# A change to a kernel

A Trainium2 kernel in Tile. Each change is traced through the code before it is run; then its result is given, and at the end why.

## The inputs

From the reference program:

~~~python
D_MODEL = 1024
BATCH = 1
SEQ = 256
DEPTH = 1
HEAD_DIM = 64
D_MIX = D_MODEL
MOBA_HEADS = (D_MIX // 2) // HEAD_DIM
NSA_HEADS = (D_MIX // 2) // HEAD_DIM
NSA_KV_GROUPS = 2
MOBA_BLOCK = 256
MOBA_TOPK = 3
MOBA_QCHUNK = 32
NSA_CMP_LEN = 32
NSA_CMP_STRIDE = 16
NSA_CMP_HIDDEN = 256
NSA_SLC_BLOCK = 64
NSA_SLC_TOPN = 16
NSA_WINDOW = 512
NSA_QCHUNK = 64
NSA_N_GATES = 3
REL_BUCKETS = 32
REL_MAX_EXACT = REL_BUCKETS // 2
REL_MAX_DIST = 128
N_BIAS_HEADS = MOBA_HEADS + NSA_HEADS
D_FF = 2816
RMS_EPS = 1e-6
PROJ_SIZES = (MOBA_HEADS * HEAD_DIM,) * 3 + (NSA_HEADS * HEAD_DIM,) + (NSA_KV_GROUPS * HEAD_DIM,) * 6 + (NSA_HEADS * NSA_N_GATES,)
D_IN_PROJ = sum(PROJ_SIZES)
PROJ_SPLITS = tuple(int(s) for s in np.cumsum(PROJ_SIZES)[:-1])
MIX_WIDTH = D_MODEL
PLE_DIM = 256
DA_WIDTH = MIX_WIDTH // 2
DA_HEADS = 4
DA_V_DIM = DA_WIDTH // DA_HEADS
DA_HEAD_DIM = DA_V_DIM // 2
ROT_DIM = DA_HEAD_DIM // 4
ROPE_THETA = 500000.0
Q_BLOCK = 128
HG_HEADS = 4
CHUNK = 64
def setup_inputs(seed=0):
    out = dict(first_inputs(seed))
    for name, value in second_inputs(seed + 1).items():
        if name != "x":
            out[name + "_2"] = value
    return out
def setup_inputs(seed=0):
    import zlib
    import numpy as np
    out = dict(_drawn_inputs(seed))
    spreads = {}
    factors = {'cmp_pos_k': 3.38,
     'lam_q1_2': 6.765,
     'lam_k1_2': 5.739,
     'lam_q2_2': 174.272,
     'hg_lb_gamma_2': 3.766,
     'hg_norm_g_2': 2.847,
     'ffn_conv_b_2': 6.377,
     'norm_ple_g_2': 21.254,
     'lam_k2_2': 64.0,
     'da_subln_g_2': 3.359,
     'norm_ffn_g_2': 2.862}
    for name, (base, spread) in spreads.items():
        noise = np.random.default_rng([zlib.crc32(name.encode()), seed]).standard_normal(out[name].shape)
        drawn = base * np.exp(spread * noise) if base else spread * noise
        out[name] = jnp.asarray(drawn.astype(out[name].dtype))
    for name, factor in factors.items():
        out[name] = (out[name] * factor).astype(out[name].dtype)
    return out
~~~

## The kernel

This version passes the check below. Parts that the changes do not touch are left out, as marked.

~~~python
import math
import numpy as np
import concourse.bacc as bacc
import concourse.bass as bass
import concourse.tile as tile
from concourse import mybir
from concourse.bass_utils import run_bass_kernel_spmd
F32 = mybir.dt.float32
F32R = mybir.dt.float32r
I32 = mybir.dt.int32
U8 = mybir.dt.uint8
AF = mybir.ActivationFunctionType
ALU = mybir.AluOpType
AX = mybir.AxisListType
PSUM = bass.MemoryType.PSUM
DRAM = bass.MemoryType.DRAM
P = 128
S = 256
D = 1024
KD = D // P
DFF = 2816
KF = DFF // P
NEG = -1e30
# ... lines 24 to 30 stand in the diff
NG, NS, NT, NO = 4, 2, 1, 1
RM = 33
LEVELS = (1, 2, 4, 8, 16, 32, 64)
GAINS = ["norm_ffn1", "norm_mix", "norm_ffn2", "norm_final", "norm_mix_g_2", "norm_ffn_g_2", "norm_ple_g_2",
         "final_norm_g_2"]
C_GAIN = 0
C_CW = C_GAIN + 8 * len(GAINS)
C_CB = C_CW + 3 * KF
C_GAMMA = C_CB + KF
C_POS = C_GAMMA + 16
C_END = C_POS + 32
R_LAM = 0
R_SUB = 256
R_HGN = 384
R_FREQ = 512
R_END = 520
def _pieces(w):
    k, n = w.shape
    return np.ascontiguousarray(w.reshape(k // P, P, n // 256, 256).transpose(1, 2, 0, 3)).reshape(P, -1)
def _kt(w):
    k, n = w.shape
    return np.ascontiguousarray(w.reshape(k // P, P, n).transpose(1, 0, 2)).reshape(P, -1)
def _col(v):
    return np.asarray(v).reshape(-1, P).T
def _bucket(d):
    n = np.maximum(d, 0)
    nf = np.maximum(n, 1).astype(np.float32)
    large = 16 + (np.log(nf / np.float32(16)) / np.float32(math.log(8.0)) * np.float32(16)).astype(np.int32)
    return np.where(n < 16, n, np.minimum(large, 31))
def _onehot(d):
    r = np.where(d >= 0, _bucket(d), 32)
    return (np.arange(33)[:, None] == r[None, :]).astype(np.float32)
def _constants():
    ident = np.eye(P, dtype=np.float32)
# ... lines 65 to 72 left out
    vmask = ((rgn[:, None] % 32) // 16 == np.arange(P)[None, :] // 64).astype(np.float32)
    return {
        "c_ident": np.concatenate([ident, vmask], 1),
# ... lines 76 to 78 left out
def _layout(inp):
# ... lines 80 to 84 left out
    for n in ("w_ffn1_gate", "w_ffn1_up", "w_ffn1_down", "w_ffn2_gate", "w_ffn2_up", "w_ffn2_down",
              "w_ffn_gate_2", "w_ffn_up_2", "w_ffn_down_2", "w_in_2", "w_out_2", "w_ple_2", "w_ple_gate_2",
              "cmp_w1_k", "cmp_w1_v"):
        a[n] = _pieces(one(n))
    w = one("w_in")
    qb = w[:, 1536:2048].reshape(D, 2, 4, 64).transpose(0, 2, 1, 3).reshape(D, 512)
    a["w_in"] = _pieces(np.concatenate(
        [w[:, 2048:2304], w[:, 2304:2432], w[:, 2560:2688], w[:, 2432:2560], w[:, 2688:2816], qb, w[:, :1536]], 1))
    a["w_in_g"] = _kt(w[:, 2816:2840])
    wo = one("w_out")
    a["w_out"] = _pieces(np.concatenate(
# ... lines 96 to 100 left out
    cols.append(one("ffn_conv_w_2").reshape(3, KF, P).transpose(2, 1, 0).reshape(P, -1))
    cols.append(_col(one("ffn_conv_b_2")))
    cols.append(g["hg_lb_gamma_2"].reshape(2, 2, 4, P).transpose(3, 0, 1, 2).reshape(P, 16))
    for n in ("cmp_pos_k", "cmp_pos_v"):
        cols.append(one(n).reshape(16, P).T)
    a["cols"] = np.concatenate(cols, 1)
    freq = np.float32(500000.0) ** (-np.arange(8, dtype=np.float32) / np.float32(8))
    a["rows"] = np.concatenate([one(n) for n in ("lam_q1_2", "lam_k1_2", "lam_q2_2", "lam_k2_2", "da_subln_g_2",
# ... lines 109 to 112 left out
class Net:
    def __init__(self, tc, I, out, tap=None):
        self.tc, self.nc, self.I, self.out = tc, tc.nc, I, out
        self.tap = tap or (lambda name, ap: None)
        self.npiece = 0
        self.lanes = {}
        self.busy = False
        self.share = SHARE[0]
    def weave(self, lane, *gens):
        self.lanes.setdefault(lane, [1, []])[1].extend(gens)
    def tick(self):
        for lane in self.lanes.values():
            lane[0] -= 1
            if lane[0] <= 0 and lane[1]:
                self.advance(lane)
    def advance(self, lane):
        while lane[1]:
            w = next(lane[1][0], None)
            if w is not None:
                lane[0] = w
                return
            lane[1].pop(0)
    def finish(self, *names):
        for n in names:
            while self.lanes[n][1]:
                self.advance(self.lanes[n])
    def t2(self, name, dt=F32, cols=512):
        return self.p_t2.tile([P, cols], dt, tag="t2", name=name)
# ... lines 141 to 144 left out
    def pa(self, name, tag="s"):
        bufs = {"s": NS, "t": NT, "o": NO}[tag]
        return self.p_ps.tile([P, 512], F32, tag=tag, name=name, bufs=bufs)
    def piece(self, name, off, n=2048, parts=1):
# ... lines 149 to 155 left out
        def split(a, b):
            nc.scalar.copy(hi[:, a:b], raw[:, a:b])
# ... lines 158 to 178 left out
    def gemm_b(self, W, X, name, kt=KD, mid=None):
        ps = self.pg(name)
        for k in range(kt):
            if k == 5 and mid:
                next(mid)
            for m in range(2):
                self.mm3(ps[:, m * S:(m + 1) * S], W, X, m * P, k, k, k == 0 and m == 0, k == kt - 1 and m == 1)
            self.tick()
        return ps
    def gemm_a(self, W, X, name, kt=KD):
# ... lines 189 to 192 left out
        for k in range(kt):
            for tt in range(2):
                o = ps[:, tt * S:(tt + 1) * S]
                ts = slice(tt * P, (tt + 1) * P)
# ... lines 197 to 199 left out
            self.tick()
# ... lines 201 to 214 left out
    def sq_add(self, acc, xpair):
# ... lines 216 to 218 left out
        if acc is None:
# ... lines 220 to 223 left out
    def sum_col(self, acc):
        pn = self.pa("pn", "t")
        acc = acc if isinstance(acc, list) else [acc]
# ... lines 227 to 243 left out
    def bcast_ps(self, rc):
        nc = self.nc
        pb = self.pa("pb", "t")
        dg = self.p_w.tile([P, 2, P], F32, tag="dg", name="dg", bufs=1)
        nc.vector.tensor_mul(dg, self.ident[:, None, :].to_broadcast([P, 2, P]),
                             rc[:, :, None].to_broadcast([P, 2, P]))
        nc.tensor.matmul(pb[:, 0:S], lhsT=self.ones, rhs=dg.rearrange("p a b -> p (a b)"), start=True, stop=True)
        return pb
    def bcast(self, rc, name):
# ... lines 253 to 255 left out
        nc.scalar.copy(rb.rearrange("p (a b) -> p a b", a=2), pb[:, None, 0:S].to_broadcast([P, 2, S]))
        return rb
    def norm(self, acc):
        rc = self.rsqrt(self.mean_col(acc(), "ms"), 2, "rc")
        yield
        yield rc, self.bcast(rc, "rb")
# ... lines 262 to 273 left out
    def setup_late(self):
# ... lines 275 to 279 left out
        self.ident, self.vmask = cid[:, 0:P], cid[:, P:256]
    def setup_rest(self):
# ... lines 282 to 284 left out
        self.rows = p.tile([P, R_END], F32, name="rows")
        ld(out=self.rows, in_=bass.AP(tensor=I["rows"].tensor, offset=I["rows"].offset, ap=[[0, P], [1, R_END]]))
        self.level = p.tile([P, len(LEVELS), 2, P], U8, name="level")
        self.w2 = p.tile([P, 2, 2, 64], F32, name="w2")
        ld(out=self.w2, in_=I["cmp_w2"].rearrange("p (e j c) -> p e j c", e=2, j=2))
        self.wg = p.tile([P, KD * 24], F32, name="wg")
        ld(out=self.wg, in_=I["w_in_g"])
    def setup_bias(self):
# ... lines 293 to 305 left out
        ps = self.pa("pbias")
# ... lines 307 to 310 left out
        for i in range(2):
            ps = self.pa("pbias")
# ... lines 313 to 317 left out
    def load_bias(self, pair):
        t = self.t2("toep")
        d = self.d1
        self.nc.sync.dma_start(out=t.rearrange("p (h c) -> p h c", h=2), in_=bass.AP(
            tensor=d.tensor, offset=d.offset + pair * 1024, ap=[[1, P], [512, 2], [1, S]]))
        return t
    def setup_rope(self):
# ... lines 325 to 331 left out
        for tt in range(2):
            nc.vector.tensor_scalar_mul(ang[:, tt * 8:(tt + 1) * 8], self.rows[:, R_FREQ:R_FREQ + 8], pf[:, tt:tt + 1])
# ... lines 334 to 338 left out
        for shift in (0.25, 0.0):
# ... lines 340 to 353 left out
            self.rope.append(s)
    def setup_small(self):
# ... lines 356 to 358 left out
        lam = self.rows[:, R_LAM:R_LAM + 256].rearrange("p (a b c) -> p a b c", a=2, b=2)
# ... lines 360 to 388 left out
        nc.vector.tensor_scalar_mul(self.subg, self.rows[:, R_SUB:R_SUB + P], 1.0 - (0.8 - 0.6))
    def ffn(self, X, stat, wg, wu, wd, alpha, done, conv=False, first=None, aside=None):
# ... lines 391 to 395 left out
        def finish(c, pg, pu):
# ... lines 397 to 401 left out
            nc.scalar.activation(sg, t, AF.Gelu if conv else AF.Silu)
# ... lines 403 to 407 left out
            nc.scalar.copy(a, h)
            nc.gpsimd.tensor_sub(b, h, a.bitcast(F32))
            hh.append(a.rearrange("p (k t) -> p k t", k=2))
            hl.append(b.rearrange("p (k t) -> p k t", k=2))
        wait = []
        for c in range(KF // 2):
# ... lines 414 to 416 left out
            for k in range(KD):
                if c * KD + k == late:
                    next(stat)
                if c * KD + k == late + LATE:
                    rb = next(stat)[1]
# ... lines 422 to 427 left out
            if rb is None:
                wait.append((c, pg, pu))
# ... lines 430 to 433 left out
        for mp in range(4):
# ... lines 435 to 443 left out
            done(mp, ps, alpha)
    def conv(self, a, c):
        nc = self.nc
        o = self.t2("fc")
        for m in range(2):
# ... lines 449 to 451 left out
            nc.scalar.activation(om, am, AF.Identity, bias=self.cols[:, C_CB + j:C_CB + j + 1], scale=w(1))
# ... lines 453 to 457 left out
    def residual(self, gain):
        nc = self.nc
        def done(mp, ps, alpha):
            if mp == 0:
                done.X, done.acc = self.next_in(), None
            xp = self.x[:, 2 * mp:2 * mp + 2, :]
            xf = xp.rearrange("p a b -> p (a b)")
            if alpha == 1.0:
                nc.vector.tensor_add(xf, ps, xf)
            else:
                nc.vector.scalar_tensor_tensor(xf, in0=ps, scalar=alpha, in1=xf, op0=ALU.mult, op1=ALU.add)
            for j in range(2):
                self.put_in(done.X, 2 * mp + j, xp[:, j, :], gain)
            done.acc = self.sq_add(done.acc, xf)
        return done
    def out_proj(self, name, O, order, done, need=None):
        for r in range(2):
            js = (2 * r, 2 * r + 1)
            pcs = [self.wide(name, j) for j in js]
            pss = [self.pg("pout") for _ in js]
            head, tail = (order[:6], order[6:]) if r == 0 else ([], order)
            def step(k, W, ps, start, stop):
                if need:
                    need(k)
                for m in range(2):
                    self.mm3(ps[:, m * S:(m + 1) * S], W, O[k // 2], m * P, k, k % 2, start and m == 0, stop and m == 1)
                self.tick()
            for n, k in enumerate(head):
                for W, ps in zip(pcs, pss):
                    step(k, W, ps, n == 0, False)
            for j, W, ps in zip(js, pcs, pss):
                for n, k in enumerate(tail):
                    step(k, W, ps, not head and n == 0, n == len(tail) - 1)
                done(j, ps, 1.0)
    def split(self, dst, src):
        self.nc.scalar.copy(dst[0], src)
        self.nc.vector.tensor_sub(dst[1], src, dst[0].bitcast(F32))
# ... lines 495 to 501 stand in the diff
        nc.tensor.matmul(s[:, P:384], lhsT=q[:, P:S], rhs=k[:, 0:S], start=True, stop=True)
        lg = self.p_w.tile([P, 384], F32, tag="lg", name="lg", bufs=2)
        e = self.p_w.tile([P, 384], F32, tag="ee", name="ee", bufs=3)
        nm = self.small(2, "nm")
        den = self.small(2, "den")
        rng = (slice(0, P), slice(P, 384))
        for i, (sl, bs) in enumerate(zip(rng, (bias[:, P:S], bias[:, 0:S]))):
            nc.vector.tensor_tensor_reduce(lg[:, sl], s[:, sl], bs, op0=ALU.add, op1=ALU.min, scale=-1.0,
                                           scalar=1e20, accum_out=nm[:, i:i + 1])
            nc.scalar.activation(e[:, sl], lg[:, sl], AF.Exp, bias=nm[:, i:i + 1], scale=-1.0,
                                 accum_out=den[:, i:i + 1])
        nc.vector.reciprocal(den, den)
        for i, sl in enumerate(rng):
            if gate is None:
                nc.vector.tensor_scalar_mul(e[:, sl], e[:, sl], den[:, i:i + 1])
# ... lines 517 to 528 stand in the diff
        nc.tensor.matmul(po[:, P:S], lhsT=v1, rhs=pt[:, S:384], start=False, stop=stop)
    def evac_b(self, ps, rb, name):
        t = self.t2(name)
        self.nc.vector.tensor_mul(t, ps, rb)
        return t.rearrange("p (a b) -> p a b", a=2)
    def evac_q(self, ps, rb, name):
        t = self.t2(name)
        self.nc.vector.scalar_tensor_tensor(
            self.view(t, P - 1, [P, 4], [-1, P]), in0=ps.rearrange("p (a b) -> p a b", a=4), scalar=0.125,
            in1=rb.rearrange("p (a b) -> p a b", a=4), op0=ALU.mult, op1=ALU.mult)
        return t.rearrange("p (a b) -> p a b", a=2)
    def evac_a(self, ps, rc, name):
        t = self.t2(name)
        for tt in range(2):
            self.nc.scalar.mul(t[:, tt * S:(tt + 1) * S], ps[:, tt * S:(tt + 1) * S], rc[:, tt:tt + 1])
        return t.rearrange("p (a b) -> p a b", a=2)
    def blocks(self, ps, e, rb, pos):
        nc = self.nc
        c2 = self.t2("c2")
        c3 = c2.rearrange("p (g t) -> p g t", g=2)
        src = ps[:, e * S:(e + 1) * S]
        for g in range(2):
            r = slice(g * 64, g * 64 + 64)
            nc.vector.tensor_mul(c3[0:64, g, :], src[r, :], rb[r, 0:S])
            nc.vector.tensor_mul(c3[64:P, g, 0:S - 1], src[r, 1:S], rb[r, 1:S])
        bt = self.t2("cb")
        nc.gpsimd.memset(bt, 0.0)
        b4 = bt.rearrange("p (i g n) -> p i g n", i=16, g=2)
        nc.vector.tensor_add(b4[:, :, :, 0:15], self.view(c2, 0, [2, 16], [S, 2], [16, 15]),
                             self.view(self.cols, pos, [1, 16], [0, 2], [0, 15]))
        bh = [self.t2("cbh", F32R).rearrange("p (i c) -> p i c", c=64) for _ in range(2)]
        for h in range(2):
            src = bt[:, h * 256:(h + 1) * 256].rearrange("p (i c) -> p i c", c=32)
# ... lines 562 to 568 stand in the diff
            wh, wl = self.piece(w1, h * 2048)
            for i in range(8):
                n = h * 8 + i
                one = lambda st, sp: nc.tensor.matmul(ph[0:64, 0:S], lhsT=bh[h][:, i, :], rhs=wh[:, i, :], start=st,
                                                      stop=sp)
                two = lambda: nc.tensor.matmul(ph[0:32, 0:S], lhsT=bh[h][:, i, 0:32], rhs=wl[:, i, :], start=False,
                                               stop=False)
                if n < 15:
                    one(n == 0, False)
                    two()
# ... lines 579 to 592 stand in the diff
        pc = self.gemm_b(self.wide("w_in", 0), X, "pkc")
        pk = self.gemm_b(self.wide("w_in", 1), X, "pks", mid=stat)
        rc, rb = next(stat)
        bk = self.blocks(pc, 0, rb, C_POS)
        bv = self.blocks(pc, 1, rb, C_POS + 16)
        kT = self.evac_b(pk, rb, "ksw")
        pv = self.gemm_a(self.wide("w_in", 2), X, "pvs")
        V = self.evac_a(pv, rc, "vsw")
        gh = self.p_w.tile([P, KD, 24], F32R, tag="gh", name="gh", bufs=1)
        gl = self.p_w.tile([P, KD, 24], F32R, tag="gl", name="gl", bufs=1)
        g3 = self.wg.rearrange("p (k c) -> p k c", c=24)
        nc.scalar.copy(gh, g3)
        nc.vector.tensor_sub(gl, g3, gh.bitcast(F32))
        pgt = self.pa("pgt")
        for k in range(KD):
            for n, (w, x) in enumerate(((gh, X[0]), (gh, X[1]), (gl, X[0]))):
                nc.tensor.matmul(pgt[0:24, 0:S], lhsT=w[:, k, :], rhs=x[:, k, :], start=k == 0 and n == 0,
                                 stop=k == KD - 1 and n == 2)
        gt = self.t2("gt")
# ... lines 612 to 683 stand in the diff
        for tt in range(2):
            for a in range(8):
                nc.sync.dma_start(
# ... lines 687 to 692 stand in the diff
                nc.tensor.matmul(s[:, tt * P + r * 32:tt * P + r * 32 + 32], lhsT=qb[r][:, tt * P:(tt + 1) * P],
                                 rhs=kbd, start=True, stop=True)
        lg = self.t2("clg")[:, 0:S]
        l3 = lg.rearrange("p (h n) -> p h n", n=16)
        nc.vector.tensor_add(lg, s[:, 0:S], bias.rearrange("p a b -> p (a b)"))
        m = self.small(16, "cm")
        nc.vector.tensor_reduce(m, l3, axis=AX.X, op=ALU.max)
        nc.vector.tensor_scalar_max(m, m, -1e29)
        nc.vector.tensor_sub(l3, l3, m[:, :, None].to_broadcast([P, 16, 16]))
        nc.scalar.activation(lg, lg, AF.Exp)
        den = self.small(16, "cden")
        nc.vector.tensor_reduce(den, l3, axis=AX.X, op=ALU.add)
        nc.vector.tensor_scalar_max(den, den, 1e-30)
        nc.vector.reciprocal(den, den)
        gv = gates.rearrange("p t (g r b) -> p t r g b", g=2, r=4)
        d4 = den.rearrange("p (t r g) -> p t r g", t=2, r=4)
# ... lines 709 to 720 stand in the diff
        sig = {}
        for d, ps in enumerate((ps_f, ps_b)):
            z = self.t2("hz")
            nc.vector.tensor_mul(z, ps, rb)
            for sg in (1, -1):
                t = self.t2("hs")
                nc.scalar.activation(t, z, AF.Sigmoid, scale=float(sg))
                sig[d, sg] = t.rearrange("p (a b) -> p a b", a=2)
        out = [None] * 2
        heads = [self.hgrn_head(q, sig, j, i, out) for i in range(2)]
        return out, heads
    def hgrn_head(self, q, sig, j, i, out):
        nc = self.nc
        if True:
            h = 2 * j + i
            F, K, Q = self.t2("hf"), self.t2("hk"), self.t2("hqq")
            for d in range(2):
                sl = slice(d * S, (d + 1) * S)
                nc.vector.tensor_scalar(F[:, sl], sig[d, 1][:, i, :], scalar1=self.oml[:, d, h:h + 1],
                                        scalar2=self.lb[:, d, h:h + 1], op0=ALU.mult, op1=ALU.add)
                nc.scalar.mul(K[:, sl], sig[d, -1][:, i, :], self.oml[:, d, h:h + 1])
            kd = self.t2("hkd")[:, 0:S]
            nc.gpsimd.tensor_add(kd, K[:, 0:S], K[:, S:512])
            f3 = F.rearrange("p (d t) -> p d t", d=2)
            nc.vector.tensor_mul(Q.rearrange("p (d t) -> p d t", d=2), f3,
                                 q[:, i, :][:, None, :].to_broadcast([P, 2, S]))
            A = self.t2("hA")
            a3 = A.rearrange("p (s t) -> p s t", s=2)
            ad = self.view(A, 0, [384, 2], [1, P])
            yield W_HD
            pd = self.pa("hd_ps")
            for tt in range(2):
                ts = slice(tt * P, (tt + 1) * P)
                nc.tensor.matmul(pd[:, ts], lhsT=kd[:, ts], rhs=q[:, i, ts], start=True, stop=True)
            nc.vector.tensor_mul(ad, pd[:, 0:S].rearrange("p (a b) -> p a b", a=2),
                                 self.ident[:, None, :].to_broadcast([P, 2, P]))
            T = F
            for li, L in enumerate(LEVELS):
# ... lines 759 to 763 left out
                nc.scalar.copy(kc.rearrange("p (a b c) -> p a b c", b=2, c=L), kv)
                yield W_HL
                pl = self.pa("hl_ps")
# ... lines 767 to 778 left out
            yield W_HX
            px = self.pa("hx_ps")
            nc.tensor.matmul(px[:, 0:P], lhsT=K[:, 0:P], rhs=Q[:, P:S], start=True, stop=True)
            nc.tensor.matmul(px[:, P:S], lhsT=K[:, S + P:512], rhs=Q[:, S:S + P], start=True, stop=True)
            nc.scalar.copy(self.view(A, P, [P, 2], [1, P]), px[:, 0:S].rearrange("p (a b) -> p a b", a=2))
            out[i] = a3
            yield 1
    @staticmethod
# ... lines 787 to 789 left out
    def rope_in(self, t):
# ... lines 791 to 793 left out
        cos, sin = (self.rope[i][:, :, None, :].to_broadcast([P, 2, 4, 8]) for i in range(2))
# ... lines 795 to 801 left out
    def heads_t(self, t, scale, name):
        nc = self.nc
        pt = self.pa("ht_ps", "t")
        for i in range(2):
            for tt in range(2):
                nc.tensor.transpose(pt[:, i * S + tt * P:i * S + tt * P + P], t[:, tt, i * P:(i + 1) * P], self.ident)
        r = self.t2(name)
        if scale == 1.0:
            nc.scalar.copy(r, pt)
        else:
            nc.scalar.mul(r, pt, scale)
        return r.rearrange("p (a b) -> p a b", a=2)
    def head_norm(self, po, scale, name):
        nc = self.nc
        sq = self.t2("hnsq")
        nc.scalar.activation(sq, po, AF.Square)
# ... lines 818 to 823 left out
        nc.vector.tensor_mul(o3, po.rearrange("p (h c) -> p h c", h=4), rs[:, :, None].to_broadcast([P, 4, P]))
        if scale is not None:
            nc.vector.tensor_mul(o3, o3, scale)
        return o
    def to_out(self, o, dst):
        nc = self.nc
        pt = self.pa("ot_ps", "t")
        for i in range(2):
            for tt in range(2):
                c = tt * S + i * P
                nc.tensor.transpose(pt[:, i * S + tt * P:i * S + tt * P + P], o[:, c:c + P], self.ident)
        self.split(dst, pt.rearrange("p (a b) -> p a b", a=2))
    def mixer2(self, X, stat, done):
# ... lines 837 to 839 left out
        O = [None] * 4
        def to_out(i, o):
            O[i] = tuple(self.t2(n, F32R).rearrange("p (a b) -> p a b", a=2) for n in ("oh", "ol"))
            self.to_out(o, O[i])
        A = []
        for j in range(2):
            pq = self.gemm_b(piece(6 + j), X, "phq")
            pf = self.gemm_b(piece(8 + j), X, "phf", mid=None if j else stat)
            if j == 0:
                rc, rb = next(stat)
            pb = self.gemm_b(piece(10 + j), X, "phb")
            a, heads = self.hgrn(pq, pf, pb, j, rb)
            A.append(a)
            for n, h in enumerate(heads):
                self.weave(f"h{n % NL}", h)
        gn = self.rows[:, None, R_HGN:R_HGN + P].to_broadcast([P, 4, P])
        sub = self.subg[:, None, :].to_broadcast([P, 4, P])
        hgo = [None] * 2
        def diff(j):
            q = self.evac_a(self.gemm_a(piece(j), X, "pda"), rc, "da")
            self.rope_in(q)
            k = self.evac_a(self.gemm_a(piece(2 + j), X, "pda"), rc, "da")
            self.rope_in(k)
            q = self.heads_t(q, 0.125, "daT")
            dv = self.evac_a(self.gemm_a(piece(4 + j), X, "pdv"), rc, "dv")
            k = self.heads_t(k, 1.0, "daT")
            self.weave("d", self.diff_pair(q, k, dv, sub, lambda o: to_out(j, o)))
        def values(j):
            hv = self.evac_a(self.gemm_a(piece(12 + j), X, "phv"), rc, "hv")
            self.weave("v", self.hgrn_out(A[j], hv, hgo, j))
        def gate(j):
            pg = self.gemm_a(piece(14 + j), X, "phg")
            sg = self.t2("hg")
            for tt in range(2):
                nc.scalar.activation(sg[:, tt * S:(tt + 1) * S], pg[:, tt * S:(tt + 1) * S], AF.Silu,
                                     scale=rc[:, tt:tt + 1])
            s4 = sg.rearrange("p (q c) -> p q c", c=P)
            nc.gpsimd.tensor_mul(s4, s4, gn)
            def chain():
                while hgo[j] is None:
                    yield 1
                nc.vector.tensor_mul(sg, sg, hgo[j])
                yield W_D[4]
                to_out(2 + j, sg)
            self.weave("g", chain())
        for f, j in ORDER2:
            {"d": diff, "v": values, "g": gate}[f](j)
        def need(k):
            while O[k // 2] is None:
                self.tick()
        self.out_proj("w_out_2", O, OUT2, done, need)
    def hgrn_out(self, A, hv, hgo, j):
# ... lines 892 to 897 stand in the diff
                for st in range(2):
# ... lines 899 to 904 stand in the diff
        self.busy = True
        po = self.pa("po", "o")
        prev = None
        for i, tt in ((0, 0), (0, 1), (1, 0), (1, 1), (2, 0)):
            head = None
            if i < 2:
                head = self.diff_head(q[:, i, tt * P:(tt + 1) * P], k[:, i, :],
                                      [dv[:, st, i * P:(i + 1) * P] for st in range(2)],
                                      po[:, tt * S + i * P:tt * S + i * P + P])
                next(head)
                yield W_D[0]
            if prev:
                next(prev)
                yield W_D[1]
                next(prev, None)
# ... lines 920 to 927 stand in the diff
        nc = self.nc
        nm, den = self.small(2, "dnm"), self.small(2, "dden")
        e = self.t2("de")
        for m in range(2):
            r = slice(m * 64, m * 64 + 64)
            s = self.pa("sd_ps")
            nc.tensor.matmul(s[:, 0:S], lhsT=q[r, :], rhs=k[r, :], start=True, stop=True)
            nc.vector.tensor_reduce(nm[:, m:m + 1], s[:, 0:S], axis=AX.X, op=ALU.max, negate=True)
            nc.scalar.activation(e[:, m * S:(m + 1) * S], s[:, 0:S], AF.Exp, bias=nm[:, m:m + 1],
                                 accum_out=den[:, m:m + 1])
        nc.vector.reciprocal(den, den)
        nc.vector.tensor_mul(den[:, 1:2], den[:, 1:2], self.nlam)
        w = e[:, 0:S]
        nc.vector.tensor_scalar_mul(w, w, den[:, 0:1])
        nc.vector.scalar_tensor_tensor(w, in0=e[:, S:512], scalar=den[:, 1:2], in1=w, op0=ALU.mult, op1=ALU.add)
        yield
        pt = self.pa("dt_ps", "t")
        for i in range(2):
            nc.tensor.transpose(pt[:, i * P:(i + 1) * P], w[:, i * P:(i + 1) * P], self.ident)
        wt = self.p_w.tile([P, S], F32, tag="kc", name="dwt", bufs=4)
        nc.vector.tensor_copy(wt, pt[:, 0:S])
        yield
        for i in range(2):
            nc.tensor.matmul(po, lhsT=wt[:, i * P:(i + 1) * P], rhs=v[i], start=i == 0, stop=i == 1)
    def build(self, stop=None):
        nc, tc = self.nc, self.tc
        from contextlib import ExitStack
        with ExitStack() as es:
            pool = lambda name, bufs, **kw: es.enter_context(tc.tile_pool(name=name, bufs=bufs, **kw))
            self.p_c = pool("const", 1)
            self.p_raw = pool("raw", 3)
            self.p_hi = pool("hi", 4)
            self.p_lo = pool("lo", 4)
            self.p_x = pool("x", 1)
# ... lines 962 to 967 left out
            X = self.next_in()
            G, U = (self.piece(n, 0, parts=0) for n in ("w_ffn1_gate", "w_ffn1_up"))
            for k0, n in ((0, 1), (1, 1), (2, 2), (4, 2), (6, 2)):
                c = slice(k0 * S, (k0 + n) * S)
# ... lines 972 to 989 left out
            self.tap("x1", self.x)
            r2 = self.residual("norm_ffn2")
            self.mixer1(r1.X, self.norm(lambda: r1.acc), r2)
            self.tap("x2", self.x)
# ... lines 994 to 997 left out
            self.tap("x4", self.x)
# ... lines 999 to 1001 left out
            self.tap("x5", self.x)
            self.ple(r5.X, self.norm(lambda: r5.acc))
    def residual_final(self):
        nc = self.nc
        def done(mp, ps, alpha):
            if mp == 0:
                done.X, done.acc, done.accg = self.next_in(), None, None
# ... lines 1009 to 1013 left out
            for j in range(2):
                nc.scalar.mul(xg[:, 2 * mp + j, :], xp[:, j * S:(j + 1) * S], self.gain("norm_final", 2 * mp + j))
                self.put_in(done.X, 2 * mp + j, xg[:, 2 * mp + j, :], "norm_mix_g_2")
            done.acc = self.sq_add(done.acc, xp)
            done.accg = self.sq_add(done.accg, xg[:, 2 * mp:2 * mp + 2, :].rearrange("p a b -> p (a b)"))
        def stat():
            r1 = self.rsqrt(self.mean_col(done.acc, "ms1"), 2, "r1")
            pn = self.sum_col(done.accg)
# ... lines 1022 to 1028 left out
            yield
# ... lines 1030 to 1034 left out
            yield rc, rb
        return done, stat
    def load_p(self):
        nc = self.nc
        pt = self.p_raw.tile([P, 512], F32, tag="raw", name="pT")
        nc.sync.dma_start(out=pt, in_=self.I["pT"])
        ph, pl = (self.p_w.tile([P, 512], F32R, tag=n, name=n, bufs=1) for n in ("ph", "pl"))
        nc.scalar.copy(ph, pt)
        nc.vector.tensor_sub(pl, pt, ph.bitcast(F32))
        self.Pm = (ph.rearrange("p (k t) -> p k t", k=2), pl.rearrange("p (k t) -> p k t", k=2))
    def ple(self, X, stat):
# ... lines 1046 to 1049 left out
        for j in range(4):
# ... lines 1051 to 1053 left out
            nc.scalar.copy(t, ps)
            pw.append(t)
        acc, rb, xg = None, None, []
        for j in range(4):
# ... lines 1058 to 1066 left out
            if rb is None:
                rb = next(stat)[1]
            t, g, sq = self.t2("pgs"), self.t2("pxg"), self.t2("psq")
            for m in range(2):
                sl = slice(m * S, (m + 1) * S)
# ... lines 1072 to 1080 left out
            xg.append(g)
            if j < 3:
                if acc is not None:
# ... lines 1084 to 1088 left out
        nc.scalar.copy(rb.rearrange("p (a b) -> p a b", a=2), pb[:, None, 0:S].to_broadcast([P, 2, S]))
        nc.gpsimd.tensor_mul(xg[3], xg[3], rb)
        for j in range(4):
            for m in range(2 if j < 3 else 1):
                n = 1 if j < 3 else 2
                sl = slice(m * S, (m + n) * S)
# ... lines 1095 to 1109 left out
~~~

## The check

Each version is built for the chip and then run in the instruction-level simulator with its race detector on. The run must end, and the outputs must be finite and agree with the reference within bounds. A version can fail by a data race, a semaphore race, a deadlock, NaN or inf, wrong values, a read of memory that it has not written, or a refusal by the build. The simulator fills memory that was never written with NaN and refuses most reads of bytes that still belong to an earlier tile. Tile gives a tile its slot at its first write; tiles of one tag take their slots in the order in which the code first writes them, while other ready work may be reordered; a deadlock over slots is found when the kernel is built. The race detector takes semaphore waits and drains, with what follows from them, as order. Queue order serves between TensorE's matmuls and transposes, except in the row-tile case below; on another engine it does not order a compute instruction's write after an earlier compute instruction's read, whatever the distance. It also counts as data races, when nothing orders them, two engines on one PSUM bank and 32-partition quadrant, reads included; two matmuls from different row tiles of one tiling mode into one bank and quadrant; and two Pool instructions in which different Q7 cores both read or both write the same 16 partitions, the cores being counted from each operand's start partition. A wait on an engine's compute instruction covers its earlier compute instructions. Most reads of SBUF or PSUM bytes last written under another tensor's name are refused, padding included.

## Change 1, to the kernel above

~~~diff
--- before.py
+++ after.py
@@ -24,7 +24,9 @@
 EPS = 1e-6
 LATE = 3
 NL, W_HD, W_HL, W_HX = 2, 3, 5, 2
-W_D = 2, 2, 1, 5, 2
+W_C = 3, 1, 6
+W_M = 1, 1, 1
+W_D = 1, 2, 1, 5, 4
 ORDER2 = [("d", 0), ("v", 0), ("v", 1), ("d", 1), ("g", 0), ("g", 1)]
 OUT2 = [0, 1, 4, 5, 6, 7, 2, 3]
 SHARE = [5, 5, 5]
@@ -495,7 +497,7 @@
     def split_q(self, dst, i, po):
         v = [d[:, i, :].rearrange("p (a b) -> p a b", a=2) for d in dst]
         self.split(v, self.view(po, P - 1, [P, 2], [-1, P]))
-    def attn_map(self, q, k, bias, gate=None):
+    def attn_map(self, q, k, bias, gate, pv):
         nc = self.nc
         s = self.pa("s_ps")
         nc.tensor.matmul(s[:, 0:P], lhsT=q[:, 0:P], rhs=k[:, 0:P], start=True, stop=True)
@@ -517,12 +519,33 @@
             else:
                 nc.vector.tensor_scalar(e[:, sl], e[:, sl], scalar1=den[:, i:i + 1], scalar2=gate(i), op0=ALU.mult,
                                         op1=ALU.mult)
+        yield
         pt = self.pa("pt_ps", "t")
         for i in range(3):
             nc.tensor.transpose(pt[:, i * P:(i + 1) * P], e[:, i * P:(i + 1) * P], self.ident)
         r = self.p_w.tile([P, 384], F32, tag="pt", name="pt", bufs=3)
         nc.vector.tensor_copy(r, pt[:, 0:384])
-        return r
+        yield
+        pv(r)
+    def pipeline(self, chains, waits):
+        prev = None
+        for c in chains:
+            if isinstance(c, int):
+                yield c
+                continue
+            next(c)
+            yield waits[0]
+            if prev:
+                yield from self.rest(prev, waits)
+            prev = c
+        yield from self.rest(prev, waits)
+    @staticmethod
+    def rest(c, waits):
+        next(c)
+        yield waits[1]
+        next(c, None)
+        if waits[2]:
+            yield waits[2]
     def pv(self, po, v0, v1, pt, start, stop):
         nc = self.nc
         nc.tensor.matmul(po[:, 0:S], lhsT=v0, rhs=pt[:, 0:S], start=start, stop=False)
@@ -562,7 +585,7 @@
             nc.scalar.copy(bh[h][:, :, 0:32], src)
             nc.vector.tensor_sub(bh[h][:, :, 32:64], src, bh[h][:, :, 0:32].bitcast(F32))
         return bh
-    def compress(self, bh, w1):
+    def compress(self, bh, w1, use):
         nc = self.nc
         ph = self.pa("ph")
         for h in range(2):
@@ -579,14 +602,19 @@
                 else:
                     two()
                     one(False, True)
-        t = self.t2("ch")
-        nc.scalar.copy(t[0:32, 0:S], ph[32:64, 0:S])
-        nc.vector.tensor_add(t[0:32, 0:S], ph[0:32, 0:S], t[0:32, 0:S])
-        nc.scalar.activation(t[0:32, 0:S], t[0:32, 0:S], AF.Silu)
-        pt = self.pa("pct", "t")
-        for j in range(2):
-            nc.tensor.transpose(pt[:, j * 32:(j + 1) * 32], t[0:32, j * P:(j + 1) * P], self.ident[0:32, 0:32])
-        return pt
+                if i % 3 == 2:
+                    self.tick()
+        def chain():
+            t = self.t2("ch")
+            nc.scalar.copy(t[0:32, 0:S], ph[32:64, 0:S])
+            nc.vector.tensor_add(t[0:32, 0:S], ph[0:32, 0:S], t[0:32, 0:S])
+            nc.scalar.activation(t[0:32, 0:S], t[0:32, 0:S], AF.Silu)
+            yield W_C[0]
+            pt = self.pa("pct", "t")
+            for j in range(2):
+                nc.tensor.transpose(pt[:, j * 32:(j + 1) * 32], t[0:32, j * P:(j + 1) * P], self.ident[0:32, 0:32])
+            yield from use(pt)
+        self.weave("c", chain())
     def mixer1(self, X, stat, done):
         nc = self.nc
         self.share = SHARE[1]
@@ -612,72 +640,103 @@
         nc.vector.tensor_mul(self.view(gt, P - 1, [P, 2], [-1, P])[0:24], pgt[0:24, 0:S].rearrange("p (a b) -> p a b", a=2),
                              rb[0:24, 0:S].rearrange("p (a b) -> p a b", a=2))
         nc.scalar.activation(gt[0:24, 0:S], gt[0:24, 0:S], AF.Sigmoid)
-        pt = self.pa("pgtt", "t")
-        for tt in range(2):
-            nc.tensor.transpose(pt[:, tt * 24:tt * 24 + 24], gt[0:24, tt * P:(tt + 1) * P], self.ident[0:24, 0:24])
         gates = self.p_w.tile([P, 2, 24], F32, tag="gates", name="gates", bufs=1)
-        nc.vector.tensor_copy(gates, pt[:, 0:48].rearrange("p (a b) -> p a b", a=2))
+        def gate_chain():
+            yield W_C[0]
+            pt = self.pa("pgtt", "t")
+            for tt in range(2):
+                nc.tensor.transpose(pt[:, tt * 24:tt * 24 + 24], gt[0:24, tt * P:(tt + 1) * P], self.ident[0:24, 0:24])
+            nc.vector.tensor_copy(gates, pt[:, 0:48].rearrange("p (a b) -> p a b", a=2))
+        self.weave("c", gate_chain())
         qb = []
         for j in range(2):
             t = self.evac_q(self.gemm_b(self.wide("w_in", 3 + j), X, "pqb"), rb, "qb")
             qb += [t[:, 0, :], t[:, 1, :]]
-        hk = self.compress(bk, "cmp_w1_k")
-        h1 = self.t2("h1k")[:, 0:64].rearrange("p (j c) -> p j c", j=2)
-        nc.vector.tensor_copy(h1, hk[:, 0:64].rearrange("p (j c) -> p j c", j=2))
-        pk = self.pa("pkcmp", "t")
-        for j in range(2):
-            nc.tensor.matmul(pk[0:64, 0:32], lhsT=self.w2[:, 0, j, :], rhs=h1[:, j, :], start=j == 0, stop=j == 1)
         kbd = self.small(32, "kbd")
-        nc.vector.memset(kbd, 0.0)
-        nc.vector.tensor_copy(kbd[0:64, 0:16], pk[0:64, 0:16])
-        nc.vector.tensor_copy(kbd[64:P, 16:32], pk[0:64, 16:32])
-        hv = self.compress(bv, "cmp_w1_v")
-        h4 = self.t2("h1v").rearrange("p (j r c) -> p j r c", j=2, r=8)[:, :, 0:4, :]
-        nc.vector.tensor_copy(h4, hv[:, 0:64].rearrange("p (j c) -> p j c", j=2)[:, :, None, :].to_broadcast(
-            [P, 2, 4, 32]))
-        pvc = self.pa("pvcmp", "t")
-        for j in range(2):
-            nc.tensor.matmul(pvc[:, 0:64], lhsT=h4[:, j].rearrange("p r c -> p (r c)"), rhs=self.w2[:, 1, j, :],
-                             start=j == 0, stop=j == 1)
         vbd = self.p_w.tile([P, 2, 64], F32, tag="vbd", name="vbd", bufs=1)
-        nc.vector.tensor_mul(vbd, pvc[:, None, 0:64].to_broadcast([P, 2, 64]),
-                             self.vmask.rearrange("p (a b) -> p a b", a=2))
-        pcT = self.cmp_weights(qb, kbd, gates)
+        pcT = []
+        def keys(hk):
+            h1 = self.t2("h1k")[:, 0:64].rearrange("p (j c) -> p j c", j=2)
+            nc.vector.tensor_copy(h1, hk[:, 0:64].rearrange("p (j c) -> p j c", j=2))
+            yield W_C[1]
+            pk = self.pa("pkcmp", "t")
+            for j in range(2):
+                nc.tensor.matmul(pk[0:64, 0:32], lhsT=self.w2[:, 0, j, :], rhs=h1[:, j, :], start=j == 0, stop=j == 1)
+            nc.vector.memset(kbd, 0.0)
+            nc.vector.tensor_copy(kbd[0:64, 0:16], pk[0:64, 0:16])
+            nc.vector.tensor_copy(kbd[64:P, 16:32], pk[0:64, 16:32])
+        def values(hv):
+            h4 = self.t2("h1v").rearrange("p (j r c) -> p j r c", j=2, r=8)[:, :, 0:4, :]
+            nc.vector.tensor_copy(h4, hv[:, 0:64].rearrange("p (j c) -> p j c", j=2)[:, :, None, :].to_broadcast(
+                [P, 2, 4, 32]))
+            yield W_C[1]
+            pvc = self.pa("pvcmp", "t")
+            for j in range(2):
+                nc.tensor.matmul(pvc[:, 0:64], lhsT=h4[:, j].rearrange("p r c -> p (r c)"), rhs=self.w2[:, 1, j, :],
+                                 start=j == 0, stop=j == 1)
+            nc.vector.tensor_mul(vbd, pvc[:, None, 0:64].to_broadcast([P, 2, 64]),
+                                 self.vmask.rearrange("p (a b) -> p a b", a=2))
+            pcT.append(vbd)
+        self.compress(bk, "cmp_w1_k", keys)
+        self.weave("c", self.cmp_weights(qb, kbd, gates, pcT))
+        self.compress(bv, "cmp_w1_v", values)
         O = [(self.t2("oh", F32R).rearrange("p (a b) -> p a b", a=2), self.t2("ol", F32R).rearrange(
             "p (a b) -> p a b", a=2)) for _ in range(4)]
-        self.tap("gates", gates)
-        for r in range(4):
-            bias = self.load_bias(4 + r)
-            po = self.pa("po", "o")
-            nc.tensor.matmul(po[:, 0:S], lhsT=vbd[32 * r:32 * r + 32].rearrange("p a b -> p (a b)"),
-                             rhs=pcT[32 * r:32 * r + 32, :], start=True, stop=False)
-            for g in range(2):
-                rows = slice(g * 64, g * 64 + 64)
-                for br in range(2):
-                    c = (g * 4 + r) * 3 + 1 + br
-                    m = self.attn_map(qb[r][rows, :], kT[rows, br, :], bias[:, g * S:(g + 1) * S],
-                                      lambda i: gates[:, i, c:c + 1])
-                    vc = slice(br * P + g * 64, br * P + g * 64 + 64)
-                    self.pv(po[rows, :], V[:, 0, vc], V[:, 1, vc], m, False, br == 1)
-            o = O[2 + r // 2]
-            self.split_q(o, r % 2, po)
+        moba, ready, bias = [None] * 2, [0] * 4, []
+        def close(o, i, po):
+            self.split_q(O[o], i, po)
+            ready[o] += 1
+        def maps():
+            bias.append(self.load_bias(4))
+            for r in range(4):
+                bias.append(self.load_bias(5 + r if r < 3 else 0))
+                B, po = bias.pop(0), []
+                for g in range(2):
+                    for br in range(2):
+                        def pv(m, r=r, g=g, br=br, po=po):
+                            if not po:
+                                po.append(self.pa("po", "o"))
+                                nc.tensor.matmul(po[0][:, 0:S], lhsT=vbd[32 * r:32 * r + 32].rearrange("p a b -> p (a b)"),
+                                                 rhs=pcT[0][32 * r:32 * r + 32, :], start=True, stop=False)
+                            vc = slice(br * P + g * 64, br * P + g * 64 + 64)
+                            self.pv(po[0][g * 64:g * 64 + 64, :], V[:, 0, vc], V[:, 1, vc], m, False, br == 1)
+                            if g == 1 and br == 1:
+                                close(2 + r // 2, r % 2, po[0])
+                        rows = slice(g * 64, g * 64 + 64)
+                        c = (g * 4 + r) * 3 + 1 + br
+                        yield self.attn_map(qb[r][rows, :], kT[rows, br, :], B[:, g * S:(g + 1) * S],
+                                            lambda i, c=c: gates[:, i, c:c + 1], pv)
+                        while len(pcT) < 2:
+                            yield 1
+            for j in range(2):
+                while moba[j] is None:
+                    yield 1
+                qa, ka, va = moba[j]
+                for i in range(2):
+                    if 2 * j + i < 3:
+                        bias.append(self.load_bias(2 * j + i + 1))
+                    B, po = bias.pop(0), []
+                    for h in range(2):
+                        def pv(m, i=i, h=h, j=j, po=po, va=va):
+                            if not po:
+                                po.append(self.pa("po", "o"))
+                            vc = slice(i * P + h * 64, i * P + h * 64 + 64)
+                            self.pv(po[0][h * 64:h * 64 + 64, :], va[:, 0, vc], va[:, 1, vc], m, True, True)
+                            if h == 1:
+                                close(j, i, po[0])
+                        rows = slice(h * 64, h * 64 + 64)
+                        yield self.attn_map(qa[rows, i, :], ka[rows, i, :], B[:, h * S:(h + 1) * S], None, pv)
+        self.weave("m", self.pipeline(maps(), W_M))
         for j in range(2):
             qa = self.evac_q(self.gemm_b(self.wide("w_in", 5 + j), X, "pqa"), rb, "qa")
             ka = self.evac_b(self.gemm_b(self.wide("w_in", 7 + j), X, "pka"), rb, "ka")
             va = self.evac_a(self.gemm_a(self.wide("w_in", 9 + j), X, "pva"), rc, "va")
-            for i in range(2):
-                bias = self.load_bias(2 * j + i)
-                po = self.pa("po", "o")
-                for h in range(2):
-                    rows = slice(h * 64, h * 64 + 64)
-                    m = self.attn_map(qa[rows, i, :], ka[rows, i, :], bias[:, h * S:(h + 1) * S])
-                    vc = slice(i * P + h * 64, i * P + h * 64 + 64)
-                    self.pv(po[rows, :], va[:, 0, vc], va[:, 1, vc], m, True, True)
-                self.split_q(O[j], i, po)
-        for i in range(4):
-            self.tap(f"o1_{i}", O[i][0].bitcast(F32))
-        self.out_proj("w_out", O, [4, 5, 6, 7, 0, 1, 2, 3], done)
-    def cmp_weights(self, qb, kbd, gates):
+            moba[j] = qa, ka, va
+        def need(k):
+            while ready[k // 2] < 2:
+                self.tick()
+        self.out_proj("w_out", O, [4, 5, 6, 7, 0, 1, 2, 3], done, need)
+    def cmp_weights(self, qb, kbd, gates, out):
         nc = self.nc
         bias = self.p_w.tile([P, 2, P], F32, tag="cbias", name="cbias", bufs=1)
         d = self.d3
@@ -687,6 +746,7 @@
                     out=bias[a * 16:(a + 1) * 16, tt, :].rearrange("p (h n) -> p h n", n=16),
                     in_=bass.AP(tensor=d.tensor, offset=d.offset + 10 - 8 * tt + a,
                                 ap=[[RM, 16], [16 * RM, 8], [1, 16]]))
+        yield 2
         s = self.pa("sc_ps")
         for tt in range(2):
             for r in range(4):
@@ -709,12 +769,13 @@
         for tt in range(2):
             nc.vector.tensor_mul(d4[:, tt], d4[:, tt], gv[:, tt, :, :, 0])
         nc.vector.tensor_mul(l3, l3, den[:, :, None].to_broadcast([P, 16, 16]))
+        yield W_C[2]
         pt = self.pa("pcw", "t")
         for tt in range(2):
             nc.tensor.transpose(pt[:, tt * P:(tt + 1) * P], lg[:, tt * P:(tt + 1) * P], self.ident)
         r = self.p_w.tile([P, S], F32, tag="pcT", name="pcT", bufs=1)
         nc.vector.tensor_copy(r, pt[:, 0:S])
-        return r
+        out.append(r)
     def hgrn(self, ps_q, ps_f, ps_b, j, rb):
         nc = self.nc
         q = self.evac_b(ps_q, rb, "hq")
@@ -892,6 +953,7 @@
         nc = self.nc
         while A[0] is None or A[1] is None or self.busy:
             yield 1
+        self.busy = True
         po = self.pa("po", "o")
         for tt in range(2):
             for i in range(2):
@@ -899,6 +961,8 @@
                     nc.tensor.matmul(po[:, tt * S + i * P:tt * S + i * P + P], lhsT=A[i][:, st, tt * P:(tt + 1) * P],
                                      rhs=hv[:, st, i * P:(i + 1) * P], start=st == 0, stop=st == 1)
         hgo[j] = self.head_norm(po, None, "hgo")
+        yield W_D[3]
+        self.busy = False
     def diff_pair(self, q, k, dv, sub, to_out):
         while self.busy:
             yield 1
@@ -920,8 +984,8 @@
                 yield W_D[2]
             prev = head
         o = self.head_norm(po, sub, "dao")
+        yield W_D[3]
         self.busy = False
-        yield W_D[3]
         to_out(o)
         yield 1
     def diff_head(self, q, k, v, po):
~~~

### Trace

**1. The diff, hunk by hunk.**
- Constants: `W_C`, `W_M` are added and `W_D` becomes 1, 2, 1, 5, 4. They are tick counts only.
- `attn_map` becomes a generator with a `pv` callback. It touches PSUM tags "s" and "t" and tags `lg`, `ee`, `pt`. `pipeline` and `rest` are new.
- `compress` ticks after i=2 and i=5. Its tail becomes a chain in lane "c" (`ph` on tag "s", `pct` on tag "t").
- `mixer1`: the gate transpose goes to lane "c". `keys`, `cmp_weights` and `values` go to lane "c", the attention maps to lane "m". `po` (tag "o") is made inside callbacks, biases are loaded one ahead, and `ready` counts closed halves.
- `cmp_weights`: two yields, and `out.append(r)`.
- `hgrn_out` and `diff_pair` hold `busy` through a yield.

**2. Does any lane generator yield None and get dropped?** `advance` pops a generator when `w` is None. `gate_chain` yields 3; the compress chain yields 3, then `yield from use(pt)` gives 1; `cmp_weights` yields 2 and 6; `hgrn_out` yields 1 and 5. `attn_map` has bare yields, but only `pipeline` drives it, and `pipeline` passes on integers. Nothing is dropped.

**3. Does `attn_map` have the right number of steps?** `next(c)` runs to the first bare yield (logits, exponent, scaling). `rest` does `next(c)` (transposes, copy to `r`), then `next(c, None)`, which runs `pv(r)` and ends. There are two yields and three resumptions, so no StopIteration escapes. The last map is served by the final `yield from self.rest(prev, waits)`.

**4. Lane "c": are `gates`, `kbd`, `pcT` and `vbd` written before their readers are traced?** Dependencies follow the order in which Python issues the instructions. The `gate_chain` is woven before two `gemm_b` calls of 8 ticks each. Its first tick yields 3 and the fourth completes the `gates` copy, within the first gemm.

Compress k then ticks with no other chain in lane "c". The k chain and `cmp_weights` are woven next. Compress v ticks four times: on the first the k chain writes `ch`, on the fourth it writes `pct` and `h1`. The next tick, in the `qa` gemm, finishes `keys` with `kbd`, pops it, and runs the `cmp_weights` DMAs. Two ticks later it reads `kbd` and `gates`, and six later it appends `r`. Only then does the v chain run, ending in `pcT.append(vbd)` at about tick 13. Lane order is first in, first out, so `pcT[0]` is the weights tile. That closes.

**5. Can a map use `pcT` or `vbd` early?** The first map is started at tick 1. Control then returns to `while len(pcT) < 2: yield 1`, and `pipeline` passes these integers on without touching `prev`. The first `rest`, hence the first `pcT[0]`, comes after the second map is obtained, which needs the length to be 2. `maps` is closed over `vbd`, written by `values` just before the append.

**6. Loop closures by hand.** For r=0, g=0, br=0, the gate column is `c` = 1, bound by `c=c`; `pv` binds r, g, br and `po`. For r=3, g=1, br=1, `c` = (4+3)*3+2 = 23, the last of 24 columns. MoBA binds i, h, j, `po`, `va`. The arguments `B`, `qb[r]` and `qa` are evaluated when the generator is made.

Biases: load 4; r=0 loads 5 and pops 4; r=2 loads 7 and pops 6; r=3 loads 0 and pops 7. MoBA 0 loads 1 and pops 0, MoBA 2 loads 3 and pops 2, MoBA 3 pops 3. These match the old pairs `4 + r` and `2 * j + i`.

**7. Tag "o" has one buffer: do two `po` tiles overlap?** At the change from r=0 to r=1 the new map does only its logit step; `rest(prev)` then issues the last `self.pv` and `close`, which reads the old `po`. The new `po` is first written in the next map's `pv`. The same holds from r=3 to MoBA. While the lane waits for `moba`, the last NSA `po` stays open, yet nothing else in mixer1 uses "o". No cycle arises.

**8. Accumulation bits.** The Trainium skill's PSUM page says that `first_mm` clears a bank on the quadrants written. Interleaved gemm matmuls lie in other banks, since live tiles do not share one. Inside `po`, NSA starts once over all 128 partitions and then adds. MoBA's h=0 and h=1 start on partitions 0–63 and 64–127, which are different quadrants. `ph` accumulates across ticks in its own bank. The sums stand.

**9. Tags "t" and "s".** Every "t" tile of lanes "c" and "m" (`pgtt`, `pct`, `pkcmp`, `pvcmp`, `pcw`, `pt_ps`) should be consumed before a yield. `pct` is passed to `keys` or `values`, which copy it before their yield. `pt_ps` is copied to `r` before the yield. No "t" tile crosses a tick, so one slot suffices. Of the "s" tiles, `ph` alone crosses ticks: at most one waiting and one open, against `NS` = 4.

**10. SBUF rings.** `ee` has 3 slots and at most two maps are live; `lg` (2) is dead at the yield; `pt` (3) is consumed one step later. `cm` and `cden` die inside their step.

Tag "t2": the pool's count is in lines left out. In trace order the peak near the end of the moba gemms is `ksw`, `vsw`, two `qb`, two biases, six MoBA tiles and two to four output halves, about 16. The O tiles get slots only at `split_q`. In mixer2 the hgrn heads hold four `hs` tiles, `hq`, and F, K, Q, A and `hkd` for each of two heads, 15 per j, with possible overlap of both j. The count cannot be settled here, but that load suggests room.

**11. Can `need` spin for ever?** `ready[2]` gets r=0,1; `ready[3]` r=2,3; `ready[0]` and `ready[1]` two each. All `moba` entries are set before `out_proj`, and lane "m" then depends on nothing but ticks. `out_proj` holds its `pg` tiles and weight pieces, which lane "m" never requests. An exhausted-but-one generator may remain after the last close and issues nothing more.

**12. `busy` in mixer2.** `hgrn_out` now sets `busy`, issues `po` and `head_norm`, yields 5, and clears. No wait lies between set and clear. `diff_pair` sets it, steps through its heads, yields 5, clears, then calls `to_out`. Each holder ends by ticks alone, and `need` keeps ticking. If v1 follows v0 in one `advance`, `busy` is already False. `O[i]` is set inside `to_out` just ahead of its writes, in one step, so no half-made output is seen.

**13. Row tiles and engines.** The K=64 logit matmuls of one map use the same rows for both halves of `s`. The K=32 matmul on `vbd[32 * r:...]` starts a new `po` only after the previous one was read by `split_q`. Operands and engines are the old ones, and no Pool operand in PSUM is added.

**14. Weighing.** No fault was followed to a failure. The riskiest new access is the deferred read of `pcT[0]` and `vbd` in the first `pv`. It is closed by `while len(pcT) < 2: yield 1` together with the order in lane "c". What remains open is the unseen "t2" slot count, whose failure would be a build deadlock. The forecast is a pass.

Verdict before the run: it passes the check (chance of passing: 83 in 100).

### Result

The version passed the check.

## Why change 1 passed

A near version read memory that it had not written, or went out of bounds:

~~~text
RuntimeError: Attempt to read data for sbuf tensor vbd_2675 (id: 273) accessed memory that's uninitialized
~~~

From that version to this one:

~~~diff
--- before.py
+++ after.py
@@ -677,8 +677,8 @@
             nc.vector.tensor_mul(vbd, pvc[:, None, 0:64].to_broadcast([P, 2, 64]),
                                  self.vmask.rearrange("p (a b) -> p a b", a=2))
+            pcT.append(vbd)
         self.compress(bk, "cmp_w1_k", keys)
         self.weave("c", self.cmp_weights(qb, kbd, gates, pcT))
         self.compress(bv, "cmp_w1_v", values)
-        self.weave("c", iter((1,)))
         O = [(self.t2("oh", F32R).rearrange("p (a b) -> p a b", a=2), self.t2("ol", F32R).rearrange(
             "p (a b) -> p a b", a=2)) for _ in range(4)]
@@ -707,5 +707,5 @@
                         yield self.attn_map(qb[r][rows, :], kT[rows, br, :], B[:, g * S:(g + 1) * S],
                                             lambda i, c=c: gates[:, i, c:c + 1], pv)
-                        while not pcT:
+                        while len(pcT) < 2:
                             yield 1
             for j in range(2):
~~~

The place most likely to break is the first `pv` callback. It reads `vbd` and `pcT[0]`, which lane "c" writes over later ticks. Tile orders accesses as the code issues them, so a read issued ahead of the writer finds nothing written.

Lane "c" runs the key chain, then `cmp_weights`, then the value chain. Counting printed ticks from the start of the first `qa` gemm, `cmp_weights` appends `r` at tick 9 and `values` writes `vbd` at tick 13.

The near version waited with `while not pcT:`, and `values` appended nothing. The single entry `r` opened the gate at tick 9. The second map began there, `rest` resumed the first map at tick 10, and its `pv` was issued at tick 11, two ticks before `vbd`. The message about `vbd_2675` being uninitialized names that tile. The tick numbers are worked from the code and assume that left-out lines add no ticks.

In the passing version `pcT.append(vbd)` stands right after the `tensor_mul` that fills the tile, and `while len(pcT) < 2:` holds back the second map. `pipeline` calls `rest(prev, waits)` only after obtaining that map, so the first `pv` comes after both writes whatever the tick counts. The rule on unwritten bytes comes from the check and the message; the order comes from the code.

On a chip. No chip run of this version is shown, and a pass in the simulator leaves that open.

The trace in hindsight. The forecast was right. Step 5 decided it: the first `rest` needs the second map, which needs two entries in `pcT`, the second appended after `vbd` is written. Step 4 supplied the lane order; its "at about tick 13" agrees when ticks are counted from the start of the `qa` gemm. The gate column 23, the bias pairs and the 15 tiles per j also recount correctly.

One number in step 9 is false. It sets the "s" tiles against `NS` = 4, but the line `NG, NS, NT, NO = 4, 2, 1, 1` gives `NS` = 2; the 4 is `NG`. While compress v runs, the waiting `ph` of the key chain and the open one fill both slots. The key chain's first step, on the first tick of compress v, reads the waiting `ph`. Lane "m" is woven only after compress v, so its `s_ps`, and later `sc_ps`, need only the slot beside the value `ph`, and the conclusion of step 9 stands without the room it claimed.

Step 10 rested on the left-out "t2" count and on a guess that "suggests room"; the pass settles that no slot deadlock occurs. Step 4 also assumes that the left-out bodies of `wide` and `piece` add no ticks, but the two-entry gate does not depend on that.

To carry over. When straight-line code is split into generators advanced by ticks, check for each tile that the reader's gate counts an event placed after that tile's own write. A gate on one producer does not cover another that runs later in the same lane.
